# A change to a kernel

A Trainium2 kernel in Tile. Each change is traced through the code before it is run; then its result is given, and at the end why.

## The inputs

From the reference program:

~~~python
D_MODEL = 1024
BATCH = 1
SEQ = 256
DEPTH = 2
DEC_BATCH = 8
DEC_SEQ = 8
PAST_LEN = 2048
PAGE_SIZE = 128
N_MIXERS = 2
N_LAYERS_A = (DEPTH + 1) // 2
N_LAYERS_B = DEPTH // 2
EPS = 1e-6
D_A = 2 * D_MODEL
G_A = 8
DG_A = D_A // G_A
CHUNK_A = 128
H_B = 8
DK_B = D_MODEL // 8
DV_B = 2 * D_MODEL // H_B
D_B = H_B * DV_B
QK_B = 2 * H_B * DK_B
PROJ_B = QK_B + 2 * D_B + 2 * H_B
CONV_B = 4
CHUNK_B = 64
F_BIAS_INIT = 3.0
D_FF = 2816
CONV_F = 3
kernel_name = "hybrid_gmlp_mlstm_convffn_step"
_drawn_inputs = setup_inputs
def setup_inputs(seed: int = 0) -> dict:
    key = jax.random.key(seed)
    ks = jax.random.split(key, 32)
    def nrm(k, shape, scale):
        return jax.random.normal(k, shape, jnp.float32) * scale
    return {
        "x_prompt": nrm(ks[0], (BATCH, SEQ, D_MODEL), 1.0),
        "x_sample": nrm(ks[1], (DEC_BATCH, DEC_SEQ, D_MODEL), 1.0),
        "state_mlstm_C": nrm(ks[2], (N_LAYERS_B, DEC_BATCH, H_B, DK_B, DV_B), 0.1),
        "state_mlstm_n": nrm(ks[3], (N_LAYERS_B, DEC_BATCH, H_B, DK_B), 0.5),
        "state_mlstm_m": nrm(ks[4], (N_LAYERS_B, DEC_BATCH, H_B), 1.0),
        "state_mlstm_conv": nrm(ks[5], (N_LAYERS_B, DEC_BATCH, CONV_B - 1, QK_B), 1.0),
        "state_ffn_conv": nrm(ks[6], (DEPTH, DEC_BATCH, CONV_F - 1, D_FF), 1.0),
        "norm_mix_g": 1.0 + nrm(ks[7], (DEPTH, D_MODEL), 0.02),
        "norm_ffn_g": 1.0 + nrm(ks[8], (DEPTH, D_MODEL), 0.02),
        "final_norm_g": 1.0 + nrm(ks[9], (D_MODEL,), 0.02),
        "a_w_in": nrm(ks[10], (N_LAYERS_A, D_MODEL, 2 * D_A), D_MODEL ** -0.5),
        "a_ln_g": 1.0 + nrm(ks[11], (N_LAYERS_A, D_A), 0.02),
        "a_ln_b": nrm(ks[12], (N_LAYERS_A, D_A), 0.02),
        "a_w_s": nrm(ks[13], (N_LAYERS_A, G_A, CHUNK_A, CHUNK_A), CHUNK_A ** -0.5),
        "a_b_s": 1.0 + nrm(ks[14], (N_LAYERS_A, G_A, CHUNK_A), 0.1),
        "a_w_out": nrm(ks[15], (N_LAYERS_A, D_A, D_MODEL), D_A ** -0.5),
        "b_w_in": nrm(ks[16], (N_LAYERS_B, D_MODEL, PROJ_B), D_MODEL ** -0.5),
        "b_conv_w": nrm(ks[17], (N_LAYERS_B, CONV_B, QK_B), CONV_B ** -0.5),
        "b_conv_b": nrm(ks[18], (N_LAYERS_B, QK_B), 0.02),
        "b_bias_i": nrm(ks[19], (N_LAYERS_B, H_B), 0.1),
        "b_bias_f": F_BIAS_INIT + nrm(ks[20], (N_LAYERS_B, H_B), 0.5),
        "b_gn_g": 1.0 + nrm(ks[21], (N_LAYERS_B, D_B), 0.02),
        "b_w_out": nrm(ks[22], (N_LAYERS_B, D_B, D_MODEL), D_B ** -0.5),
        "f_w_up": nrm(ks[23], (DEPTH, D_MODEL, 2 * D_FF), D_MODEL ** -0.5),
        "f_conv_w": nrm(ks[24], (DEPTH, CONV_F, D_FF), CONV_F ** -0.5),
        "f_conv_b": nrm(ks[25], (DEPTH, D_FF), 0.02),
        "f_w_down": nrm(ks[26], (DEPTH, D_FF, D_MODEL), D_FF ** -0.5),
    }
def setup_inputs(seed=0):
    import zlib
    import numpy as np
    out = dict(_drawn_inputs(seed))
    spreads = {}
    factors = {'final_norm_g': 2.845, 'a_ln_g': 2.909, 'a_ln_b': 2.906, 'b_gn_g': 6.943, 'f_conv_b': 3.72}
    for name, (base, spread) in spreads.items():
        noise = np.random.default_rng([zlib.crc32(name.encode()), seed]).standard_normal(out[name].shape)
        drawn = base * np.exp(spread * noise) if base else spread * noise
        out[name] = __import__('jax').numpy.asarray(drawn.astype(out[name].dtype))
    for name, factor in factors.items():
        out[name] = (out[name] * factor).astype(out[name].dtype)
    return out
~~~

## The kernel

This version passes the check below. Parts that the changes do not touch are left out, as marked.

~~~python
from contextlib import ExitStack, contextmanager
import numpy as np
import concourse.bass as bass
import concourse.bacc as bacc
import concourse.tile as tile
from concourse import mybir
from concourse.bass_utils import run_bass_kernel_spmd
F32 = mybir.dt.float32
F32R = mybir.dt.float32r
AF = mybir.ActivationFunctionType
ALU = mybir.AluOpType
MULT, ADD, SUB, MAX = ALU.mult, ALU.add, ALU.subtract, ALU.max
P = 128
EPS = 1e-6
TP = 256
NB, NS = 8, 8
T = TP + NB * NS
D = 1024
KD = D // P
DA = 2048
KA = DA // P
NH = 8
# ... lines 23 to 25 left out
KF = DFF // P
CW = DV + 2
HV = 160
V_MIX, V_FFN, V_FIN, V_GN, V_LG, V_LB, V_CB, V_FB, V_FW, V_CW = 0, 16, 32, 40, 56, 72, 88, 104, 148, 280
NVEC = V_CW + 64
# ... lines 31 to 34 left out
def weave(t):
    return t.rearrange("p (a b) -> p b a", a=2)
def weave_v(t):
    return t[:, :, :CW // 2].rearrange("p a b -> p b a")
class Net:
    def __init__(self, nc, tc, I, O):
        self.nc, self.tc, self.I, self.O = nc, tc, I, O
# ... lines 42 to 51 left out
    def mm(self, out, lhsT, rhs, start, stop, skip=False):
        self.pin(self.nc.tensor.matmul(out, lhsT, rhs, start=start, stop=stop, skip_group_check=skip))
    def tr(self, out, in_, ident):
        self.pin(self.nc.tensor.transpose(out, in_, ident))
    def mm3(self, out, ah, al, bh, bl, start, stop):
        self.mm(out, ah, bh, start, False)
        self.mm(out, ah, bl, False, False)
        self.mm(out, al, bh, False, stop)
    def weights(self):
        I = self.I
        q = []
        def add(w, b, *groups, k0=0):
            for kn in groups:
                q.append((w, b, k0, kn))
                k0 += kn
        add(I["a_wv"], 0, 4)
        add(I["a_wv"], 4, 4)
        add(I["a_wv"], 0, 4, k0=4)
        for b in range(1, 4):
            add(I["a_wv"], b, 4, 4)
        add(I["a_wv"], 4, 4, k0=4)
        for b in range(5, 16):
            add(I["a_wv"], b, 8)
        for b in range(16):
            add(I["a_win"], b, 8)
        for b in range(KD):
            add(I["a_wo"], b, 8, 8)
        def ffn(l):
            for b in range(2 * KF):
                add(I["f_up"][l], b, 8)
# ... lines 82 to 88 stand in the diff
                if (h, r) == (NH - 1, 4):
                    for k0, n in ((8, 4), (12, 2)):
                        for b in (0, 1):
                            add(I["b_wo"], b, n, k0=k0)
                add(I["b_win"], 6 * h + r, 8)
                for b in self.EARLY_OUT.get((h, r), ()):
                    add(I["b_wo"], b, 8)
        add(I["b_wo"], 2, 6, k0=8)
        add(I["b_wo"], (0, 1, 2), 6, k0=14)
        for b in range(3, KD):
            add(I["b_wo"], b, 8, k0=8)
        ffn(1)
        self.wq = q
        self.loaded, self.halved, self.used = [], [], 0
# ... lines 103 to 105 left out
    def prefetch(self, n, m):
        nc = self.nc
        while len(self.loaded) < min(n, len(self.wq)):
            w, b, k0, kn = self.wq[len(self.loaded)]
            raw = self.wraw.tile([P, 8, P], F32, tag="raw", name="raw")
            if isinstance(b, tuple):
                n = kn // len(b)
                for j, m_ in enumerate(b):
                    self.last_load = nc.sync.dma_start(raw[:, j * n:j * n + n, :], w[m_, :, k0:k0 + n, :])
            else:
                for j, z in ((0, 2), (2, 4)) if len(self.loaded) < 2 else ((0, kn),):
                    self.last_load = self.hold(nc.sync.dma_start(raw[:, j:z, :], w[b, :, k0 + j:k0 + z, :]))
            self.loaded.append(raw)
        while len(self.halved) < min(m, len(self.wq)):
            i = len(self.halved)
            raw, kn = self.loaded[i], self.wq[i][3]
# ... lines 122 to 133 stand in the diff
                    self.hold(nc.vector.tensor_copy(wh[:, a, :], raw[:, a, :]))
                    self.x_parts(0)
                for c in (a, z)[not i:]:
                    self.last_split = self.hold(nc.scalar.copy(wh[:, c, :], raw[:, c, :]))
                for c in (a, z):
                    self.last_low = self.hold(nc.vector.tensor_tensor(wl[:, c, :], raw[:, c, :], wh[:, c, :].bitcast(F32), op=SUB))
                self.halved.append((wh, wl))
                continue
            self.last_split = self.hold(nc.scalar.copy(wh[:, :kn, :], raw[:, :kn, :]))
            self.last_low = nc.vector.tensor_tensor(wl[:, :kn, :], raw[:, :kn, :], wh[:, :kn, :].bitcast(F32), op=SUB)
            self.hold(self.last_low)
            self.halved.append((wh, wl))
    @contextmanager
    def behind_split(self):
        with self.tc.issue_after(self.last_split.ins), self.tc.issue_after(self.last_low.ins):
            yield
    def take(self):
        i = self.used
        self.prefetch(i + 1 + self.AHEAD, i + 1 + self.SPLIT_AHEAD)
        self.used += 1
        wl = self.halved[i]
        self.halved[i] = None
        return wl, self.wq[i][3]
    def chunk(self, ps, rhs, first, last, part=None, mid=None):
        if part is None:
            (wh, wl), kn = self.take()
        else:
# ... lines 161 to 168 stand in the diff
                    self.mm(ps[:, :T], wh[:, k, :], xl, False, False)
                if sweep:
                    self.mm(ps[:, :T], wl[:, k, :], xh, False, last and k == kn - 1)
    def block(self, kt, rhs, ps=None, mid=None):
        if ps is None:
            ps = self.psm.tile([P, 512], F32, tag="pm", name="pm")
        done = 0
        while done < kt:
            kn = self.wq[self.used][3]
            self.chunk(ps, lambda k: rhs(done + k), done == 0, done + kn == kt, mid=mid)
            done += kn
        return ps
    def natural(self, ps, xs, hooks, k):
        while k < KD:
            for f in hooks.get(k, ()):
                f()
            (wh, wl), kn = self.take()
            if self.used <= 2:
                h, l, xx = self.xh[:, 0, :], self.xl[:, 0, :], xs[:, 0, :]
                parts = [[x[:, j:j + 2, :].rearrange("p a b -> p b a") for j in (0, 2)] for x in (wh, wl)]
                for j in (0, 1):
                    for ts, x, w in (((0, 1), h, 0), ((0, 1), l, 0), ((0, 1), h, 1), ((2,), xx, 0), ((2,), xx, 1)):
                        for t in ts:
                            self.mm(ps[t][:, j * TP:(j + 1) * TP], x[:, t * P:(t + 1) * P] if t < 2 else x, parts[w][j],
                                    j == 0 and w == 0 and x is not l, False, skip=True)
                return
            for j in range(0, kn, 4):
                w, u = [x[:, j:j + 4, :].rearrange("p (c a) b -> p c b a", a=2) for x in (wh, wl)]
                h0, h1 = self.xh[:, k, :P], self.xh[:, k, P:TP]
                l0, l1 = self.xl[:, k, :P], self.xl[:, k, P:TP]
                a, z = k == 0, k == KD - 1
                for t, x, y, st, sp in ((0, h0, w, a, False), (1, h1, w, a, False), (0, l0, w, False, False),
                                        (1, l1, w, False, False), (2, xs[:, k, :], w, a, False), (0, h0, u, False, z),
                                        (1, h1, u, False, z), (2, xs[:, k, :], u, False, z)):
                    self.mm(ps[t], x, y, st, sp, skip=True)
                k += 1
    def vec(self, c):
        return self.xv[:, c:c + 1] if c < 16 else self.vecs[:, c:c + 1]
    def norm_block(self, m, gcol):
        nc = self.nc
        x, h, l = self.xT[:, m, :], self.xh[:, m, :], self.xl[:, m, :]
        if gcol != V_MIX:
# ... lines 211 to 213 left out
        self.hold(nc.vector.scalar_tensor_tensor(l, x, g, h.bitcast(F32), op0=MULT, op1=SUB))
    def square_block(self, m, keep=False):
        nc = self.nc
        x = self.xT[:, m, :]
# ... lines 218 to 220 left out
        else:
            self.sq = self.tp.tile([P, T], F32, tag="sq", name="sq", bufs=2)
            self.sq_made = nc.scalar.activation(self.sq, x, AF.Square)
            if not keep:
                self.acc_made = nc.vector.tensor_tensor(self.acc, self.acc, self.sq, op=ADD)
    def tokens(self, a, t):
        return a[:, (0, P, T - P)[t]:(P, TP, T)[t]]
    def norm_cols(self, parts=None, twice=False):
        nc = self.nc
        parts = parts or [self.acc]
        pc = self.psa.tile([P, 512], F32, tag="pa", name="pc")
        pv = pc[:, 0:6].rearrange("p (t e) -> p t e", e=2)
        for t in range(3):
            for i, a in enumerate(parts):
                self.mm(pv[:, t, :], self.tokens(a, t), self.ones[:, :2], i == 0, i == len(parts) - 1)
        rc = self.tp.tile([P, 3], F32, tag="rc", name="rc", bufs=2)
        ms = self.tp.tile([P, 3], F32, tag="ms", name="ms", bufs=2)
        self.mean_made = nc.vector.tensor_scalar(ms, pv[:, :, 0], 1.0 / D, EPS, op0=MULT, op1=ADD)
        if twice:
            self.ms_made = nc.scalar.copy(ms[:64, 2:3], ms[64:, 2:3])
        self.rc_made = nc.gpsimd.tensor_tensor(rc, ms, self.mhalf.to_broadcast([P, 3]), op=ALU.pow)
        self.rc = rc
    def norm_row(self, split=True):
        nc = self.nc
        if not split:
            dg = self.tp.tile([P, T], F32, tag="sq", name="dg", bufs=2)
            pb = self.psa.tile([P, 512], F32, tag="pa", name="pb")
            for t, (c0, cs) in enumerate(((0, slice(0, P)), (P, slice(0, P)), (TP, slice(64, P)))):
                nc.vector.tensor_scalar(dg[:, c0:c0 + cs.stop - cs.start], self.ident[:, cs], self.rc[:, t:t + 1], None, op0=MULT)
            self.mm(pb[:, :T], self.ones, dg, True, True)
            rb = self.tp.tile([P, T], F32, tag="rb", name="rb", bufs=1)
            self.rb_made = nc.scalar.copy(rb, pb[:, :T])
            self.rb = rb
            return
        self.norm_spread(self.norm_diag())
    def norm_diag(self, vector=False):
# ... lines 257 to 263 left out
        nc.vector.tensor_tensor(rcl, self.rc, rcf, op=SUB)
# ... lines 265 to 272 left out
    def norm_spread(self, parts):
        nc = self.nc
        dh, dl = parts
        pb = self.psa.tile([P, 512], F32, tag="pa", name="pb")
        self.mm(pb[:, :T], self.onesr, dh, True, False)
        self.mm(pb[:, :T], self.onesr, dl, False, True)
        rb = self.tp.tile([P, T], F32, tag="rb", name="rb", bufs=1)
        self.rb_made = nc.scalar.copy(rb, pb[:, :T])
        self.rb = rb
    def x_rhs(self, k):
        return self.xh[:, k, :], self.xl[:, k, :]
    def residual(self, m, ps):
        x = self.xT[:, m, :]
        self.nc.vector.tensor_tensor(x, ps[:, :T], x, op=ADD)
# ... lines 287 to 290 left out
    def split_y(self, yh, yl, y):
        self.split(halves(yh), halves(yl), parity(y))
    def split(self, yh, yl, y):
        self.parts = (self.nc.scalar.copy(yh, y), self.nc.vector.tensor_tensor(yl, y, yh.bitcast(F32), op=SUB))
    def layer_a(self):
        nc, tc, I, O = self.nc, self.tc, self.I, self.O
        with tc.tile_pool(name="ya", bufs=1) as yp, tc.tile_pool(name="la", bufs=1) as lp:
# ... lines 298 to 311 left out
            def x_in(k):
                c = slice(16 + k * T, 16 + k * T + T)
                self.hold(nc.sync.dma_start(self.xv[:, c], I["xv"][:, c]))
            def x_parts(k):
                self.norm_block(k, V_MIX)
                nc.gpsimd.tensor_copy(xs[:, k, :64], self.xh[:, k, TP:T])
                nc.gpsimd.tensor_copy(xs[:, k, 64:], self.xl[:, k, TP:T])
# ... lines 319 to 324 left out
            def load_ws():
# ... lines 326 to 328 left out
                for (r, c), (_, z) in (quads, quads[::-1]):
# ... lines 330 to 332 left out
                self.pin(nc.sync.dma_start(bs, I["a_bs"].to_broadcast([P, NH, P])))
                with tc.issue_after(self.rc_made.ins):
                    nc.gpsimd.tensor_tensor(ws, ws, trit.unsqueeze(1).to_broadcast([P, NH, P]), op=MULT)
                    for r, c in quads:
                        nc.gpsimd.tensor_tensor(wss[r, :, c], wss[r, :, c], bdt[r].unsqueeze(1).to_broadcast([64, NH, 64]), op=MULT)
            def row_sums():
                wsh = lp.tile([P, NH, P], F32R, name="wsh")
                wsl = lp.tile([P, NH, P], F32R, name="wsl")
                with self.behind_split():
                    self.split(wsh, wsl, ws)
                for i in range(2):
                    pr = self.psa.tile([P, 512], F32, tag="pa", name="pr")
                    for w, a, z in ((wsh, True, False), (wsl, False, True)):
                        self.mm(pr, self.onesr, w[:, 4 * i:4 * i + 4, :].rearrange("p g t -> p (g t)"), a, z)
                    nc.scalar.copy(rsum[:, 4 * i:4 * i + 4, :].rearrange("p g t -> p (g t)"), pr)
            def group(q, hooks, k=0):
                if q not in vps:
                    pool, tag = (self.psa, "pa") if q % 2 else (self.psm, "pm")
                    vps[q] = [pool.tile([P, 512], F32, tag=tag, name="pv_a") for _ in range(3)]
                self.natural(vps[q], xs, hooks, k)
            def v_out(q):
# ... lines 354 to 357 left out
                for par, r, o in ((0, slice(64, P), slice(0, 64)), (1, slice(0, 64), slice(64, P))):
                    nc.scalar.copy(tmp[r], s4[o, :, par, :])
                    nc.vector.tensor_tensor(tmp[r], s4[r, :, par, :], tmp[r], op=ADD)
# ... lines 361 to 380 left out
            self.pin(nc.sync.dma_start(self.vecs[:, 16:], I["vecs"][:, 16:]))
            group(1, {1: (squares,), 6: (lambda: self.norm_cols(twice=True), lambda: v_out(0))}, 1)
            rows = []
            group(2, {0: (lambda: v_out(1), load_ws), 4: (lambda: rows.append(self.norm_diag()),)})
            group(3, {0: (lambda: self.norm_spread(*rows), lambda: v_out(2))})
# ... lines 386 to 388 left out
            def v_stats():
                for r, o in ((slice(64, P), slice(0, 64)), (slice(0, 64), slice(64, P))):
                    nc.scalar.copy(sts[r, 4:, :], sts[o, :4, :])
                for t in range(3):
                    nc.vector.bn_aggr(mv[:, t, :], st[:, t] if t < 2 else sts)
                nc.vector.tensor_scalar(ve, mv[:, :, 1], EPS, None, op0=ADD)
                nc.gpsimd.tensor_tensor(rs, ve, self.mhalf.to_broadcast([P, 3]), op=ALU.pow)
# ... lines 396 to 401 left out
            def gains_in(q):
# ... lines 403 to 405 left out
                for par, r in enumerate((slice(64, P), slice(0, 64))):
                    self.pin(nc.sync.dma_start(gB[r], I["a_ln_g"][par:par + 1, cs].to_broadcast([64, 512])))
                    self.pin(nc.sync.dma_start(bB[r], I["a_ln_b"][par:par + 1, cs].to_broadcast([64, 512])))
                gains.append((gB, bB))
            def v_rows(q):
# ... lines 411 to 415 left out
                nc.vector.tensor_tensor(bB, bB, gB, op=ADD)
# ... lines 417 to 419 left out
            def mix(b):
                g = b // 2
                pm = self.psa.tile([P, 512], F32, tag="pa", name="pmix")
                for t in range(2):
                    self.mm(pm[:, t * P:(t + 1) * P], v[:, t, b * P:(b + 1) * P], ws[:, g, :], True, True)
                if b % 2 == 0:
                    self.mm(pm[:, TP:TP + P], vs[:, g, :], wss[:, g, :], True, True)
                    ms[g] = pm[:, TP:TP + 64]
                    ms[g, 1] = pm[:, TP + 64:TP + P]
                sm = ms.pop((g, 1)) if b % 2 else ms.pop(g)
                b2 = lp.tile([P, 1, P], F32, tag="b2", name="b2", bufs=2)
                nc.vector.scalar_tensor_tensor(b2, rsum[:, g:g + 1, :], self.vec(V_LB + b), bs[:, g:g + 1, :], op0=MULT, op1=ADD)
                y = self.tp.tile([P, T], F32, tag="yf", name="y_a", bufs=2)
                lg = self.vec(V_LG + b)
                nc.vector.scalar_tensor_tensor(
                    y[:, :TP].rearrange("p (c t) -> p c t", c=2), pm[:, :TP].rearrange("p (c t) -> p c t", c=2), lg,
                    b2.to_broadcast([P, 2, P]), op0=MULT, op1=ADD)
                nc.vector.scalar_tensor_tensor(
                    y[:, TP:].rearrange("p (b t) -> p b t", b=NB), sm.rearrange("p (b t) -> p b t", b=NB), lg,
                    b2[:, :, :NS].to_broadcast([P, NB, NS]), op0=MULT, op1=ADD)
# ... lines 440 to 446 stand in the diff
                if b == 0:
                    row_sums()
                    v_stats()
                t = lp.tile([P, T], F32, tag="ur", name="ur", bufs=2)
                nc.vector.tensor_tensor(halves(t), parity(ps[:, :T]), halves(self.rb), op=MULT)
                u = lp.tile([P, T], F32, tag="u", name="u", bufs=6)
                nc.scalar.activation(u, t, AF.Gelu_apprx_tanh)
                us[b] = u
                if 2 <= b < 2 + len(tables):
                    with tc.issue_after(self.last_load.ins):
                        nc.sync.dma_start(*tables[b - 2])
                if b in (9, 12):
                    gains_in(b // 3 - 3)
# ... lines 460 to 468 left out
            for m in range(KD):
                self.residual_norm(m, self.block(KA, rhs), V_FFN)
                if m in (1, 3):
                    v_rows(m // 2)
    def ffn(self, l, gnext):
        nc, tc, I, O = self.nc, self.tc, self.I, self.O
        NPAD = 2 + TP + 10 * NB
        NC = NPAD - 2
        with tc.tile_pool(name=f"yf{l}", bufs=1) as yp, tc.tile_pool(name=f"lf{l}", bufs=1) as lp:
            yh = yp.tile([P, KF, T], F32R, name=f"yh_f{l}")
            yl = yp.tile([P, KF, T], F32R, name=f"yl_f{l}")
            stt = self.fst[l]
            nst = lp.tile([P, KF, 18], F32, name=f"fns{l}")
            pads = []
            for i in range(3):
                pd = lp.tile([P, NPAD], F32, name=f"fpad{l}_{i}")
                nc.gpsimd.memset(pd[:, 0:2], 0.0)
                pads.append(pd)
            gls = {}
            def conv(b, ps):
# ... lines 489 to 491 left out
                nc.vector.tensor_tensor(pd[:, 2:258], ps[:, :TP], self.rb[:, :TP], op=MULT)
                nc.vector.tensor_tensor(ps_[:, :, 2:10], ps[:, TP:T].rearrange("p (b e) -> p b e", e=8),
                                        self.rb[:, TP:].rearrange("p (b e) -> p b e", e=8), op=MULT)
# ... lines 495 to 499 left out
                for i in (1, 2):
                    nc.vector.scalar_tensor_tensor(cv, pd[:, i:i + NC], self.vec(w + i * KF), cv, op0=MULT, op1=ADD)
                gl = lp.tile([P, T], F32, tag="gl", name="fgl", bufs=4)
                nc.scalar.activation(gl[:, :TP], cv[:, :TP], AF.Gelu_apprx_tanh)
                nc.scalar.activation(gl[:, TP:].rearrange("p (b e) -> p b e", e=8),
                                     cv[:, 256:].rearrange("p (b e) -> p b e", e=10)[:, :, 2:10], AF.Gelu_apprx_tanh)
                gls[b] = gl
            def gate(b, ps):
                gl = gls.pop(b)
                y = self.tp.tile([P, T], F32, tag="yf", name="y_f", bufs=2)
                nc.vector.tensor_tensor(y, ps[:, :T], self.rb, op=MULT)
                nc.vector.tensor_tensor(y, y, gl, op=MULT)
                self.split_y(yh[:, b, :], yl[:, b, :], y)
            for i in range(KF // 2):
                b = 2 * i
                p0 = self.block(KD, self.x_rhs)
                if i == 0:
# ... lines 517 to 523 stand in the diff
                    conv(b, p0)
                    conv(b + 1, self.block(KD, self.x_rhs))
                gate(b, self.block(KD, self.x_rhs) if i else p2)
                gate(b + 1, self.block(KD, self.x_rhs))
            nc.sync.dma_start(O["f_state"][l], nst)
            rhs = lambda k: (yh[:, k, :], yl[:, k, :])
            if gnext is not None:
                for m in range(KD):
                    self.residual_norm(m, self.block(KF, rhs), gnext)
            else:
                self.final(lambda m: self.block(KF, rhs), lp)
    def final(self, block, lp):
        nc, O = self.nc, self.O
        xg = lp.tile([P, KD, T], F32, name="xg")
        def gain(m, c=slice(0, T)):
            return nc.scalar.activation(xg[:, m, c], self.xT[:, m, c], AF.Copy, scale=self.vec(V_FIN + m))
        last = KD - 1
        for m in range(last):
            self.residual(m, block(m))
            self.square_block(m)
            gain(m)
        ps = block(last)
        x = self.xT[:, last, :]
        sq = self.tp.tile([P, T], F32, tag="sq", name="sq", bufs=2)
        pcs = [self.psa.tile([P, 512], F32, tag="pa", name="pc") for _ in range(3)]
# ... lines 549 to 551 left out
        rows = {}
        def turn(t, m0, m1):
            if t not in rows:
                pool, tag = ((self.psm, "pm"), (self.psa, "pa"))[t]
                rows[t] = [pool.tile([P, 512], F32, tag=tag, name="pt") for _ in range(2)]
            for m in range(m0, m1):
                self.tr(rows[t][m // 4][:, m % 4 * P:(m % 4 + 1) * P], xg[:, m, cols[t]], self.ident)
        def power(a, z):
            nc.gpsimd.tensor_tensor(rc[:, a:z], ms[:, a:z], self.mhalf.to_broadcast([P, z - a]), op=ALU.pow)
        for t in range(3):
            self.mm(pcs[t][:, :2], self.tokens(self.acc, t), self.ones[:, :2], True, False)
        for c in cols:
            self.pin(nc.vector.tensor_tensor(x[:, c], ps[:, c], x[:, c], op=ADD))
            self.pin(nc.scalar.activation(sq[:, c], x[:, c], AF.Square))
        self.pin(gain(last, cols[0]))
        self.pin(gain(last, slice(P, T)))
        turn(0, 0, 2)
        for t in range(3):
            self.mm(pcs[t][:, :2], self.tokens(sq, t), self.ones[:, :2], False, True)
            self.pin(nc.vector.tensor_scalar(ms[:, t:t + 1], pcs[t][:, :1], 1.0 / D, EPS, op0=MULT, op1=ADD))
# ... lines 572 to 576 left out
        def out(t, a, z, make):
            b, o = a // 512, a % 512
            self.pin(make(y[:, t, a:z], rows[t][b][:, o:o + z - a], rc[:, t:t + 1]))
# ... lines 580 to 584 left out
        pb = self.psm.tile([P, 512], F32, tag="pm", name="pb")
        self.mm(pb[:, :64], rc[:, 2:3].to_broadcast([P, P]), self.ident[:, 64:], True, True)
        ys = lp.tile([P, KD, 64], F32, name="y_s")
        self.pin(nc.vector.tensor_tensor(ys, xg[:, :, TP:], pb[:, :64].unsqueeze(1).to_broadcast([P, KD, 64]), op=MULT))
        nc.sync.dma_start(O["y"][:, 2 * D:], ys)
    def layer_b(self):
        nc, tc, I, O = self.nc, self.tc, self.I, self.O
        mm, mm3 = self.mm, self.mm3
# ... lines 593 to 595 left out
        with ExitStack() as ctx:
            lp = ctx.enter_context(tc.tile_pool(name="lb", bufs=1))
            stt, mk = self.bst, self.mk
# ... lines 599 to 605 left out
            for i in range(3):
                pd = lp.tile([P, NPAD], F32, name=f"bpad{i}")
                nc.gpsimd.memset(pd[:, 0:3], 0.0)
                pads.append(pd)
# ... lines 610 to 613 left out
            def apart(x):
                return x.rearrange("p (j e) -> p j e", e=32)[:, :, :16]
            def gates(rp):
                bif, rst, selr = self.bif, self.rst, self.selr
                RS = rp.tile([P, 384], F32, name="RS")
                nc.gpsimd.memset(RS, 0.0)
                nc.gpsimd.memset(X.bitcast(F32), 0.0)
                m0 = bif[:8, 1:1 + NB]
                def row(name, n=T):
                    return rp.tile([8, n], F32, name=name)
                b, m, aM, g = [row("g" + str(i)) for i in range(4)]
                zi, az = [rp.tile([40, T], F32, name=n) for n in ("zi", "az")]
                ig, z, az = zi[:8], zi[32:], az[32:]
# ... lines 627 to 642 stand in the diff
                with tc.issue_after(first.ins):
# ... lines 644 to 652 stand in the diff
                with tc.issue_after(ln.ins):
                    nc.scalar.activation(mo[:, 0:1], bif[:8, 0:1], AF.Tanh)
                v_epi(0, 0, p1)
                state_in(0)
                low = qk_epi(0, 1, self.block(KD, self.x_rhs))
                nc.vector.tensor_tensor_scan(b, rst[32:, 0, :], az, 0.0, op0=MULT, op1=SUB)
                nc.vector.tensor_tensor(a, ig, b, op=SUB)
                nc.vector.tensor_copy(aM, a)
                nc.vector.tensor_scalar(aM[:, 0:1], a[:, 0:1], 0.0, None, op0=MAX)
                nc.vector.tensor_tensor(aM[:, TP::NS], a[:, TP::NS], m0, op=MAX)
                nc.vector.tensor_tensor_scan(M, rst[:8, 1, :], aM, -1e30, op0=ADD, op1=MAX)
                nc.vector.tensor_tensor(m, b, M, op=ADD)
                nc.gpsimd.tensor_copy(mo[:, 0:1], m[:, TP - 1:TP])
# ... lines 666 to 668 left out
                nc.vector.tensor_tensor(seg(wi[:, :64]), m0.unsqueeze(2).to_broadcast([8, NB, NS]), seg(M[:, TP:]), op=SUB)
                nc.vector.tensor_tensor(wi[:, 64:72], m0, ML, op=SUB)
                nc.scalar.activation(Xf[:, T:392], wi, AF.Exp)
                nc.sync.dma_start(I["rows"], Xf)
                nc.vector.tensor_copy(X[0:8], Xf)
                nc.vector.tensor_tensor(X[32:40], Xf, X[0:8].bitcast(F32), op=SUB)
                nc.vector.tensor_scalar(gnh, self.vecs[:, V_GN:V_GN + 16], 0.5, None, op0=MULT)
                nc.vector.tensor_scalar(g[:, :TP], a[:, :TP], M[:, TP - 1:TP], None, op0=SUB)
                nc.vector.tensor_tensor(seg(g[:, TP:]), seg(a[:, TP:]), ML.unsqueeze(2).to_broadcast([8, NB, NS]), op=SUB)
# ... lines 678 to 682 left out
                v_epi(0, 1, self.block(KD, self.x_rhs))
                state_in(0)
                o_epi(0, 0, self.block(KD, self.x_rhs))
                with tc.issue_after(low.ins):
                    ps = self.block(KD, self.x_rhs)
                pt = self.psm.tile([P, 512], F32, tag="pm", name="pt")
# ... lines 689 to 694 left out
            S = [dict() for _ in range(NH)]
            Y = {}
            def qk_epi(h, j, ps):
                s = S[h]
                blk = j * NH + h
                pd = pads[(2 * h + j) % 3]
                ps_ = pd[:, 259:].rearrange("p (b e) -> p b e", e=11)
                nc.gpsimd.tensor_copy(ps_[:, :, 0:3], stt[:, blk, :].rearrange("p (b e) -> p b e", e=3))
                nc.vector.tensor_tensor(pd[:, 3:259], ps[:, :TP], self.rb[:, :TP], op=MULT)
                nc.vector.tensor_tensor(ps_[:, :, 3:11], seg(ps[:, TP:T]), seg(self.rb[:, TP:]), op=MULT)
                nc.gpsimd.tensor_copy(nst[:, blk, 0:24].rearrange("p (b e) -> p b e", e=3), ps_[:, :, 8:11])
                nc.gpsimd.tensor_copy(nst[:, blk, 24:27], pd[:, 256:259])
                cv = lp.tile([P, NC], F32, tag="cv", name="bcv", bufs=2)
                w = V_CW + blk
                nc.scalar.activation(cv, pd[:, 0:NC], AF.Identity, scale=self.vec(w), bias=self.vec(V_CB + blk))
                for i in (1, 2, 3):
                    nc.vector.scalar_tensor_tensor(cv, pd[:, i:i + NC], self.vec(w + 16 * i), cv, op0=MULT, op1=ADD)
# ... lines 712 to 714 left out
                nc.vector.scalar_tensor_tensor(qs[:, :TP], th[:, :TP], 1.0, cv[:, :TP], op0=ADD, op1=MULT)
                tv, c_ = [x[:, 256:].rearrange("p (b e) -> p b e", e=11)[:, :, 3:11] for x in (th, cv)]
                nc.vector.scalar_tensor_tensor(seg(qs[:, TP:T]), tv, 1.0, c_, op0=ADD, op1=MULT)
# ... lines 718 to 721 left out
                if j:
                    nc.scalar.copy(qs[:, T:384], qs[:, TP:T])
                self.split(hh, ll, qs[:, :n])
                s["qk"[j]] = (qs, hh, ll)
                return self.parts[1]
            def v_epi(h, j, ps):
                vT = lp.tile([P, 384], F32, tag="vT", name="vTb", bufs=2)
                nc.scalar.copy(vT[:, :T], ps[:, :T])
                made = nc.scalar.copy(vT[:, T:384], ps[:, TP:T])
                if h == 1 and not j:
                    self.behind(S[h]["th"], made)
                S[h].setdefault("vT", []).append(vT)
            def rows_in(h):
                mb = hp.tile([P, 392], F32, tag="Mb", name="Mb", bufs=3)
                nc.sync.dma_start(mb, I["rows"][h:h + 1, :].to_broadcast([P, 392]))
                S[h]["rows"] = mb
            def scores(h):
# ... lines 739 to 741 left out
                pb = s["rows"] if h else self.psa.tile([P, 512], F32, tag="pa", name="pMb")
                sc = self.psa.tile([P, 512], F32, tag="pa", name="psc")
                mm3(sc[:, :TP], kh, kl, qh, ql, True, True)
                mm(sc[:, TP:384], k[:, P:TP], q[:, P:TP], True, True)
                mm(sc[:, 384:448], k[:, TP:384], q[:, TP:T], True, True)
                if not h:
                    mm(pb[:, :392], sel, X, True, True)
# ... lines 749 to 772 left out
                self.split(Ph[:, :384], Pl, Pf[:, :384])
                self.split(apart(Ps[:64, 0, :]), apart(Ps[:64, 1, :]), pairs(Pf[:64, 384:]))
                both = Ps.rearrange("p i (j e) -> p i j e", e=32)[:, :, :, :16]
                nc.scalar.copy(both[64:], both[:64])
                s["P"] = (Ph, Pl, dec)
            def v_nat(h):
                s = S[h]
                pv = [self.psa.tile([P, 512], F32, tag="pa", name="pv") for _ in range(2)]
# ... lines 781 to 824 left out
            def k_mask(h):
                _, _, kgs, kgz = S[h]["kg"]
# ... lines 827 to 850 left out
                num = [self.psa.tile([P, 512], F32, tag="pa", name="num") for _ in range(2)] + [s["num2"]]
# ... lines 852 to 894 left out
            def state_prompt(h):
                s = S[h]
                kgh, kgl, _, _ = s["kg"]
                pc = self.psa.tile([P, 512], F32, tag="pa", name="pCp")
# ... lines 899 to 930 left out
                    pt = self.psa.tile([P, 512], F32, tag="pa", name="phn")
# ... lines 932 to 945 left out
            with tc.tile_pool(name="rows", bufs=1) as rp:
                gates(rp)
            hp = ctx.enter_context(tc.tile_pool(name="hb", bufs=1))
# ... lines 949 to 962 left out
            for i in range(2):
                dns.append(hp.tile([P, 3], F32, name=f"dn{i}"))
                mvs.append(hp.tile([P, 3, 2], F32, name=f"mv{i}"))
            def blk():
                return self.block(KD, self.x_rhs)
            part, done = {}, {}
            def begin(m):
                new = m not in part
                if new:
                    part[m], done[m] = self.psm.tile([P, 512], F32, tag="pm", name="pm"), 8
                n = self.wq[self.used][3]
                self.chunk(part[m], lambda k: Y[done[m] + k], new, False)
                done[m] += n
            for h in range(NH):
# ... lines 977 to 979 left out
                if h:
                    qk_epi(h, 0, blk())
                    early(h, 0)
                    qk_epi(h, 1, blk())
# ... lines 984 to 986 left out
                    ps = blk()
# ... lines 988 to 993 left out
                    v_epi(h, 1, blk())
# ... lines 995 to 1000 left out
                if h == 1:
                    o_epi(h, 0, blk())
# ... lines 1003 to 1011 left out
                if h > 1 and not last:
                    o_epi(h, 0, blk())
# ... lines 1014 to 1026 left out
                if h and not last:
                    o_epi(h, 1, blk())
# ... lines 1029 to 1046 left out
            ps = blk()
# ... lines 1048 to 1054 left out
            o_epi(h, 1, self.block(KD, self.x_rhs, self.psa.tile([P, 512], F32, tag="pa", name="pm")))
# ... lines 1056 to 1058 left out
            updates.append(state_sample(h, 1, True))
            for m in range(KD):
                ps = part.get(m)
                if ps is None:
                    ps = self.block(8, lambda k: Y[8 + k])
                else:
                    if m == 0:
                        rest = self.take()[0]
# ... lines 1067 to 1072 left out
    def run(self):
        nc, tc, I, O = self.nc, self.tc, self.I, self.O
        with tc.tile_pool(name="const", bufs=1) as cp, tc.tile_pool(name="xp", bufs=1) as xp, \
                tc.tile_pool(name="wraw", bufs=4) as wraw, tc.tile_pool(name="wsp", bufs=3) as wsp, \
                tc.tile_pool(name="tp", bufs=2) as tp, \
                tc.tile_pool(name="psm", bufs=3, space=bass.MemoryType.PSUM) as psm, \
                tc.tile_pool(name="psa", bufs=5, space=bass.MemoryType.PSUM) as psa:
            self.wraw, self.wsp, self.tp, self.psm, self.psa = wraw, wsp, tp, psm, psa
            self.xv = xp.tile([P, 16 + KD * T], F32, name="xT")
            self.xT = self.xv[:, 16:].rearrange("p (k t) -> p k t", k=KD)
            self.xh = xp.tile([P, KD, T], F32R, name="xh")
            self.xl = xp.tile([P, KD, T], F32R, name="xl")
            self.vecs = cp.tile([P, NVEC], F32, name="vecs")
            self.ident = cp.tile([P, P], F32, name="ident")
            self.ones = cp.tile([P, P], F32, name="ones")
            self.mhalf = cp.tile([P, 1], F32, name="mhalf")
            self.fst = [cp.tile([P, KF, 16], F32, name=f"fst{l}") for l in range(2)]
            self.bst = cp.tile([P, 16, 24], F32, name="bst")
            self.bif = cp.tile([40, 1 + NB], F32, name="bif")
# ... lines 1092 to 1097 stand in the diff
            self.prefetch(2, 0)
            nc.vector.memset(self.mhalf, -0.5)
            warm = cp.tile([P, 1], F32, name="warm")
            nc.scalar.activation(warm, self.mhalf, AF.Gelu_apprx_tanh)
            nc.vector.memset(self.ones, 1.0)
            self.onesr = cp.tile([P, P], F32R, name="onesr")
            nc.gpsimd.memset(self.onesr.bitcast(F32), 1.0)
            pw = psa.tile([P, 512], F32, tag="pa", name="pw")
            one = nc.const_aps.tensor(1.0, [P, 512], mybir.dt.bfloat16)
# ... lines 1107 to 1112 stand in the diff
            self.low_last = False
            self.ffn(1, None)
def _blocks(w, order=None):
    K, N = w.shape
    b = w.reshape(K // P, P, N // P, P).transpose(2, 1, 0, 3)
    return np.ascontiguousarray(b if order is None else b[order])
def _cols(v):
    return v.reshape(-1, P).T
def _lay_out(i):
    a = {}
    x = np.concatenate([i["x_prompt"].reshape(TP, D), i["x_sample"].reshape(NB * NS, D)])
    a["vecs"] = np.ascontiguousarray(np.concatenate(
        [_cols(i[n]) for n in ("norm_mix_g", "norm_ffn_g", "final_norm_g", "b_gn_g", "a_ln_g", "a_ln_b", "b_conv_b", "f_conv_b",
                               "f_conv_w", "b_conv_w")], axis=1))
    a["xv"] = np.ascontiguousarray(np.concatenate([a["vecs"][:, :16], x.reshape(T, KD, P).transpose(2, 1, 0).reshape(P, KD * T)], axis=1))
    w = _blocks(i["a_w_in"][0])
    a["a_win"] = np.ascontiguousarray(w[:16])
    v = w[16:].reshape(4, 4, P, 4, 2, P).transpose(0, 3, 2, 4, 1, 5).reshape(4, 4, P, 2, 2, P, 2)
    a["a_wv"] = np.ascontiguousarray(v.transpose(0, 1, 2, 3, 4, 6, 5).reshape(16, P, 8, P))
    a["a_wo"] = _blocks(i["a_w_out"][0])
    ws = i["a_w_s"][0]
    a["a_ws"] = np.ascontiguousarray(ws.transpose(2, 0, 1))
    a["a_wss"] = np.ascontiguousarray(np.tile(ws[:, :NS, :NS].transpose(2, 0, 1), (NB, 1, NB)))
    a["a_bs"] = i["a_b_s"].reshape(1, NH, P)
    for n in ("a_ln_g", "a_ln_b"):
        a[n] = np.ascontiguousarray(i[n].reshape(NH, 2, P).transpose(1, 0, 2)).reshape(2, NH * P)
    order = []
    for p in range(KF // 2):
        order += [2 * p, 2 * p + 1, KF + 2 * p, KF + 2 * p + 1]
    a["f_up"] = np.stack([_blocks(i["f_w_up"][l], order) for l in range(2)])
    a["f_dn"] = np.stack([_blocks(i["f_w_down"][l]) for l in range(2)])
    a["f_state"] = np.ascontiguousarray(i["state_ffn_conv"].reshape(2, 16, KF, P).transpose(0, 3, 2, 1))
    order = []
    for h in range(NH):
# ... lines 1147 to 1157 stand in the diff
    a["b_if"][32:, 0] = i["b_bias_f"][0]
    a["b_state"] = np.ascontiguousarray(i["state_mlstm_conv"][0].reshape(24, 16, P).transpose(2, 1, 0))
    C = i["state_mlstm_C"][0]
    n = i["state_mlstm_n"][0]
    c0 = np.zeros((NH, P, NB, CW), C.dtype)
    c0[..., :DV] = C.transpose(1, 2, 0, 3)
    c0[..., DV] = n.transpose(1, 2, 0)
    a["C0"] = c0
    f = np.float32
    a["ident"] = np.eye(P, dtype=f)
    s = np.arange(P)
    a["trit"] = (s[:, None] <= s[None, :]).astype(f)
    q = np.arange(64)
    a["bdt"] = ((q[:, None] // NS == q[None, :] // NS) & (q[:, None] <= q[None, :])).astype(f)
    seg = np.zeros((40, 2, T), f)
# ... lines 1173 to 1177 left out
    sel = np.zeros((P, P), f)
    sel[[0, 32]] = 1.0
    a["sel"] = sel
    b, q = np.arange(NB), s // 32
    m = (s[:, None] % 32) // NS == b[None, :] % 4
    a["blk"] = (m & ((q[:, None] < 2) | (q[:, None] == 2 + b[None, :] // 4))).astype(f)
    return a
_OUTS = dict(y=(P, KD * T), chunk_v=(2, 64, NH * P), f_state=(2, P, KF, 18), b_state=(P, 16, 27), Cp=(NH, P, CW),
             Cs=(NH, P, NB, CW), m=(8, 9))
def kernel(**inputs):
    arrays = _lay_out({k: np.asarray(v) for k, v in inputs.items()})
    nc = bacc.Bacc("TRN2", target_bir_lowering=False, num_devices=1)
    I = {k: nc.dram_tensor("in_" + k, v.shape, F32, kind="ExternalInput").ap() for k, v in arrays.items()}
    I["rows"] = nc.dram_tensor("rows", (NH, 392), F32).ap()
# ... lines 1192 to 1196 left out
    c = np.ascontiguousarray
    y = np.concatenate([o["y"][:, :D], o["y"][:, D:2 * D], o["y"][:, 2 * D:].reshape(P, KD, T - TP).transpose(2, 1, 0).reshape(T - TP, D)])
    fs = o["f_state"].transpose(0, 3, 2, 1).reshape(2, 18, DFF)
    bs = o["b_state"].transpose(2, 1, 0).reshape(27, DA)
    return (c(y[:TP]).reshape(1, TP, D), c(y[TP:]).reshape(NB, NS, D),
            c(o["Cp"][:, :, :DV]).reshape(1, 1, NH, DK, DV), c(o["Cp"][:, :, DV]).reshape(1, 1, NH, DK), c(o["m"][:, 0]).reshape(1, 1, NH),
            c(bs[24:]).reshape(1, 1, 3, DA), c(fs[:, 16:]).reshape(2, 1, 2, DFF),
            c(o["chunk_v"].reshape(2, 64, NH, P).transpose(1, 2, 0, 3)).reshape(1, NB, NS, DA),
            c(o["Cs"][..., :DV].transpose(2, 0, 1, 3)).reshape(1, NB, NH, DK, DV), c(o["Cs"][..., DV].transpose(2, 0, 1)).reshape(1, NB, NH, DK),
            c(o["m"][:, 1:].T).reshape(1, NB, NH),
            c(bs[:24]).reshape(1, NB, 3, DA), c(fs[:, :16]).reshape(2, NB, 2, DFF))
~~~

## The check

Each version is built for the chip and then run in the instruction-level simulator with its race detector on. The run must end, and the outputs must be finite and agree with the reference within bounds. A version can fail by a data race, a semaphore race, a deadlock, NaN or inf, wrong values, a read of memory that it has not written, or a refusal by the build. The simulator fills memory that was never written with NaN and refuses most reads of bytes that still belong to an earlier tile. Tile gives a tile its slot at its first write; tiles of one tag take their slots in the order in which the code first writes them, while other ready work may be reordered; a deadlock over slots is found when the kernel is built.

## Change 1, to the kernel above

~~~diff
--- before.py
+++ after.py
@@ -82,7 +82,6 @@
             for b in range(KD):
                 add(I["f_dn"][l], b, 8, 7, 7)
         ffn(0)
-        add(I["b_wg"], 0, 8)
         for h in range(NH):
             for r in range(6):
                 r = (0, 2, 1, 3, 4, 5)[r] if h == 0 else r
@@ -122,12 +121,6 @@
             self.loaded[i] = None
             wh = self.wsp.tile([P, 8, P], F32R, tag="wh", name="wh")
             wl = self.wsp.tile([P, 8, P], F32R, tag="wl", name="wl")
-            if self.wq[i][0] is self.I["b_wg"]:
-                nc.scalar.copy(wh[:, :, 64:], raw[:, :, 64:])
-                nc.scalar.copy(wl[:, :, :64], raw[:, :, :64])
-                nc.vector.tensor_tensor(wl[:, :, 64:], raw[:, :, 64:], wh[:, :, 64:].bitcast(F32), op=SUB)
-                self.halved.append((None, wl))
-                continue
             if i < 2:
                 a, z = slice(0, 2), slice(2, 4)
                 if not i:
@@ -161,8 +154,9 @@
             (wh, wl), kn = part
         for sweep in ((0, 1) if self.low_last else (2,)):
             for k in range(kn):
-                if mid and k == mid[0] and sweep != 1:
-                    mid[1]()
+                for k_, s_, do in mid or ():
+                    if k == k_ and (s_ == sweep or sweep == 2):
+                        do()
                 xh, xl = [weave(x) for x in rhs(k)]
                 if sweep != 1:
                     self.mm(ps[:, :T], wh[:, k, :], xh, first and k == 0, False)
@@ -440,7 +434,7 @@
                 nc.vector.tensor_tensor(y, y, us.pop(b), op=MULT)
                 self.split_y(yh[:, b, :], yl[:, b, :], y)
             tables = ((self.fst[0], I["f_state"][0]), (self.bst, I["b_state"]), (self.rst, I["seg"]), (self.selr, I["sel"]),
-                      (self.bif, I["b_if"]), (self.mk, I["blk"]), (self.fst[1], I["f_state"][1]))
+                      (self.bif, I["b_if"]), (self.gate, I["b_wg"]), (self.mk, I["blk"]), (self.fst[1], I["f_state"][1]))
             mixed = 0
             for b in range(16):
                 ps = self.block(KD, self.x_rhs)
@@ -517,7 +511,7 @@
                     self.norm_cols()
                     p1 = self.block(KD, self.x_rhs)
                     rows = self.norm_diag()
-                    p2 = self.block(KD, self.x_rhs, mid=(2, lambda: self.norm_spread(rows)))
+                    p2 = self.block(KD, self.x_rhs, mid=((2, 0, lambda: self.norm_spread(rows)),))
                     conv(b, p0)
                     conv(b + 1, p1)
                 else:
@@ -627,16 +621,20 @@
                 Xf = row("Xf", 392)
                 a, M = RS[0:8, 0:T], Xf[:, 0:T]
                 wi = row("wi", 72)
-                pg = self.psm.tile([P, 512], F32, tag="pm", name="pg")
-                (_, wg), _ = self.take()
-                for k in range(KD):
-                    mm(pg[:, :T], wg[:, k, :], weave(self.xh[:, k, :]), k == 0, False)
-                    mm(pg[:, :T], wg[:, k, :], weave(self.xl[:, k, :]), False, k == KD - 1)
-                gr = rp.tile([64, T], F32, name="gr")
-                nc.scalar.copy(gr, pg[64:, :T])
-                gr_made = nc.vector.tensor_tensor(gr, pg[:64, :T], gr, op=ADD)
+                pg = self.psa.tile([P, 512], F32, tag="pa", name="pg")
+                pz = self.psa.tile([P, 512], F32, tag="pa", name="pz")
+                grh, grl = [rp.tile([P, T], F32R, name=n) for n in ("grh", "grl")]
+                def shares():
+                    for k in range(0, KD, 4):
+                        for j in range(4):
+                            mm(pg[32 * j:32 * j + 32, :T], self.wg[:, k + j, :], self.xT[:, k + j, :], k == 0, k > 0, skip=True)
+                    self.split(grh, grl, pg[:, :T])
+                def add_up():
+                    for g_ in (grh, grl):
+                        mm(pz[:, :T], self.gsum, g_, g_ is grh, g_ is grl)
                 with tc.issue_after(self.acc_made.ins):
-                    p0 = self.block(KD, self.x_rhs, mid=(2, lambda: self.norm_cols(twice=True)))
+                    p0 = self.block(KD, self.x_rhs, mid=((0, 1, shares), (0, 1, lambda: self.norm_cols(twice=True))))
+                gr_made = self.parts[1]
                 self.behind(gr_made, self.mean_made)
                 with tc.issue_after(self.ms_made.ins):
                     first = nc.scalar.copy(sel, selr)
@@ -644,9 +642,9 @@
                     nc.scalar.activation(mo[:, 0:1], bif[:8, 0:1], AF.Softplus)
                 rows = self.norm_diag(True)
                 with tc.issue_after(self.sq_made.ins):
-                    p1 = self.block(KD, self.x_rhs, mid=(6, lambda: self.norm_spread(rows)))
+                    p1 = self.block(KD, self.x_rhs, mid=((3, 0, add_up), (2, 1, lambda: self.norm_spread(rows))))
                 state_in(0)
-                nc.vector.tensor_tensor(zi, gr[:40], self.rb[:40, :], op=MULT)
+                nc.vector.tensor_tensor(zi, pz[:40, :T], self.rb[:40, :], op=MULT)
                 qk_epi(0, 0, p0)
                 nc.vector.tensor_scalar(zi, zi, bif[:, 0:1], None, op0=ADD)
                 ln = nc.scalar.activation(az, z, AF.Softplus, scale=-1.0)
@@ -1092,6 +1090,9 @@
             self.rst = cp.tile([40, 2, T], F32, name="rst")
             self.selr = cp.tile([P, P], F32, name="selr")
             self.mk = cp.tile([P, NB], F32, name="mk")
+            self.gate = cp.tile([P, 2 * P], F32, name="gate")
+            self.wg = cp.tile([P, KD, 32], F32, name="wg")
+            self.gsum = cp.tile([P, P], F32R, name="gsum")
             self.weights()
             self.strict = True
             self.hold(nc.sync.dma_start(self.xv[:, :16 + T], I["xv"][:, :16 + T]))
@@ -1107,6 +1108,11 @@
             for i in range(7):
                 self.mm(pw, one[:, :P], one, True, True)
             self.layer_a()
+            raw = self.gate[:, :P].rearrange("p (k e) -> p k e", e=16)
+            nc.gpsimd.memset(self.wg[:, :, 16:], 0.0)
+            gain = self.vecs[:, V_MIX + 8:V_MIX + 16]
+            nc.vector.tensor_tensor(self.wg[:, :, :16], raw, gain.unsqueeze(2).to_broadcast([P, KD, 16]), op=MULT)
+            nc.scalar.copy(self.gsum, self.gate[:, P:])
             self.ffn(0, V_MIX + 8)
             self.low_last = True
             self.layer_b()
@@ -1147,11 +1153,11 @@
         order += [h, NH + h, 16 + 2 * h, 17 + 2 * h, 32 + 2 * h, 33 + 2 * h]
     w = i["b_w_in"][0]
     a["b_win"] = _blocks(w[:, :48 * P], order)
-    g = np.zeros((KD, P, P), w.dtype)
-    for c in (0, 64):
-        g[:, :, c:c + 8] = w[:, 48 * P:48 * P + 8].reshape(KD, P, 8)
-        g[:, :, c + 32:c + 40] = w[:, 48 * P + 8:].reshape(KD, P, 8)
-    a["b_wg"] = np.ascontiguousarray(g.transpose(1, 0, 2))[None]
+    g = np.zeros((P, 2 * P), w.dtype)
+    g[:, :P] = w[:, 48 * P:].reshape(KD, P, 16).transpose(1, 0, 2).reshape(P, P)
+    for r in range(P):
+        g[r, P + r % 8 + 32 * (r // 8 % 2)] = 1.0
+    a["b_wg"] = g
     a["b_wo"] = _blocks(i["b_w_out"][0])
     a["b_if"] = np.zeros((40, 1 + NB), w.dtype)
     a["b_if"][:8] = np.concatenate([i["b_bias_i"].T, i["state_mlstm_m"][0].T], axis=1)
~~~

### Trace

1. The diff, hunk by hunk.
- `weights`: the one-chunk entry `add(I["b_wg"], 0, 8)` leaves the stream.
- `prefetch`: the special split for `b_wg` goes, with its writes to half of a `wh`/`wl` pair.
- `chunk`: `mid` becomes a tuple of `(k, sweep, do)`.
- `layer_a` tables: `(self.gate, I["b_wg"])` is inserted, so there are eight DMAs.
- `ffn`: `mid=((2, 0, ...),)`.
- `gates`, first part: `pg` moves from tag `pm` to `pa`; `pz` (`pa`), `grh` and `grl` are new; `shares` and `add_up` are new.
- `gates`, second part: two callbacks in the p1 block; `zi` reads `pz[:40, :T]`.
- `run`, allocation: `gate` [128, 256], `wg` [128, 8, 32], `gsum` [128, 128].
- `run`, after `layer_a`: a memset of half of `wg`, a product of `raw` and `gain` into the other half, a copy into `gsum`.
- `_lay_out`: `b_wg` becomes [128, 256].

2. Does removing the stream entry leave a `take` unmatched? The old `(_, wg), _ = self.take()` in `gates` is removed as well, so p0 now takes the first `b_win` block. The stream keeps its alignment. No `halved` entry of the form `(None, wl)` remains for anyone to unpack.

3. Do the callbacks fire once each? In layer B `low_last` is True, so sweeps are 0 and 1. For p0, both entries are `(0, 1, ...)`: after eight k of sweep 0, at k = 0 of sweep 1, `shares` runs and then `norm_cols`. For p1, `add_up` runs at sweep 0, k = 3, and `norm_spread` at sweep 1, k = 2. In `ffn(1)` `low_last` is set False, so the sweep is 2 and `sweep == 2` accepts the entry at k = 2. The b_win and f_up entries there have kn = 8, so each block is one chunk and nothing fires twice.

4. The tables: `if 2 <= b < 2 + len(tables)` covers b = 2 to 9, one table each, inside the 16 blocks. `gate` is loaded at b = 7, whole: both sides are [128, 256] F32. The later reads of `self.gate` are therefore of written bytes.

5. The layout: `raw` views 128 columns as k = 8 by e = 16, which matches `reshape(KD, P, 16).transpose(1, 0, 2)`. In `gsum`, row r = 32j + e selects column e for e below 8 and 32 + e − 8 for e from 8 to 15. Rows with e from 16 to 31 also have ones, but there `wg[:, :, 16:]` is zero. So input gates reach rows 0–7 and forget gates rows 32–39, as `zi[:8]` and `zi[32:]` expect.

6. Do the four groups in bank `pg` clear each other's bits? For k = 0, j = 0 to 3, each matmul has start True and writes partitions 32j to 32j+31; for k = 4, the same four have start False. The Trainium skill's PSUM page says that on this chip the cleared region is the bank over the quadrants written. Each j owns one whole quadrant, so the second trip adds to the first. All 128 rows are written before `self.split(grh, grl, pg[:, :T])`. Each matmul has K = 128 and row position 0, so these are not different row tiles meeting in one bank.

7. Is `xT` in the same column order as `weave(xh)`? `residual` adds `ps` straight to `xT`. `split_y` stores `parity(y)` into `halves(yh)`, and `weave` undoes exactly that, so `ps` of the FFN output is in token order, and so is `xT`. The permutation of `xh` in `norm_block` is in left-out lines, but `shares` reads `xT` unpermuted and `rb` multiplies in token order. This closes.

8. Slots: `pa` has five. First writes go `pg`, `pc` (norm_cols), `pz`, `pb`. `pg` is released after the split, `pc` after its mean, and `pz` after `zi`. Even all four held at once fit in five, so no cycle appears over these slots. Is `pz` legal? `gsum` and both `gr` tiles are F32R written by Scalar or Vector; the two matmuls start and stop one group. `zi` has one PSUM and one SBUF input. Constants grow by 2.5 KiB per partition, and the total cannot be formed.

9. `behind(gr_made, self.mean_made)` has its body left out. `gr_made` is now `self.parts[1]`, the Vector low part of the split in `shares`; `norm_cols` does not touch `parts`. Neither instruction depends on the other's data, so one edge between them makes no cycle from printed lines.

10. Who writes what the new `wg` product reads? The line is `gain = self.vecs[:, V_MIX + 8:V_MIX + 16]`, with `V_MIX` = 0, so columns 8 to 15 of the tile `vecs`. The printed load of that tile is `self.vecs[:, 16:], I["vecs"][:, 16:]`, columns 16 upward only. Columns 0 to 15 come to the chip in another tile: `a["xv"]` begins with `a["vecs"][:, :16]`, and `self.xv[:, :16 + T]` is loaded from it.

11. Could columns 8 to 15 of `vecs` still be filled elsewhere? `vec(c)` answers: `self.xv[:, c:c + 1] if c < 16 else self.vecs[:, c:c + 1]`. Every gain below 16 is taken from `xv`, which would be needless if `vecs` held it. All other printed reads of `vecs` are at V_GN = 40 and above or through `vec`. Left-out lines cannot be checked, but no printed line writes these columns.

12. Consequence: `vecs` is in the `const` pool, first written at its columns 16 upward, and it never shares a slot with an earlier tile. The bytes of columns 8 to 15 hold the simulator's NaN fill, not another tile's data. `raw * NaN` makes `wg[:, :, :16]` NaN for every k. `shares` carries it to `pg`, `add_up` to `pz` (0 × NaN is NaN too, so every row), then `zi`, the gates, m and every output of layer B. It does not depend on the schedule.

13. Weighing: stream, callbacks, layout, PSUM groups and slots close. The one fault is the gain read from the wrong tile, met at the Vector product right after `layer_a`. The cause is a never-written read. Since such bytes are filled with NaN while refusal applies to bytes of an earlier tile, the forecast is that it shows as NaN on the way, with a reported unwritten read as the second possibility.

Verdict before the run: it produces NaN or inf (chance of passing: 4 in 100).

### Result

The version read memory that it had not written, or went out of bounds.

~~~text
RuntimeError: Attempt to read data for sbuf tensor vecs_79 (id: 9) accessed memory that's uninitialized
~~~

## Trying a fix

Steps 10 to 12 found this fault. The message's tensor vecs is the tile that `gain` slices at columns 8 to 15, while its printed load starts at column 16. The repair has to read these gains from `self.xv`, the tile that `vec` uses for every column below 16.

~~~diff
--- before.py
+++ after.py
@@ -1111,5 +1111,5 @@
             raw = self.gate[:, :P].rearrange("p (k e) -> p k e", e=16)
             nc.gpsimd.memset(self.wg[:, :, 16:], 0.0)
-            gain = self.vecs[:, V_MIX + 8:V_MIX + 16]
+            gain = self.xv[:, V_MIX + 8:V_MIX + 16]
             nc.vector.tensor_tensor(self.wg[:, :, :16], raw, gain.unsqueeze(2).to_broadcast([P, KD, 16]), op=MULT)
             nc.scalar.copy(self.gsum, self.gate[:, P:])
~~~

The first load of `xv` covers its columns 0 to 15, and `xT` starts at column 16, so the residual updates leave the gains intact. The shape stays [128, 8], and no space is added. What remains is what the early stop hid, such as the order around `shares` and `add_up`. Steps 6 to 8 found the PSUM groups and slots sound, so a pass is likely. Chance of passing: 85 in 100.

The patched version passed the check.

The run confirms that reading the gains from `self.xv` passes the whole check; the patched version was not run on a chip. The patch cures the fault and gives up no part of the change and no overlap that the printed lines show. No other printed line slices `vecs` directly below column 16. The pass covers the change's other hunks only together, so no single one is proven by it.

## Why change 1 failed

The deciding rule, that a Vector instruction's read of unwritten SBUF bytes is refused, comes from the message; which columns are written comes from the code. The accessor `vec` sends every column below 16 to `xv`. The new line bypassed it.

A chip would be harmed too (not run): with no write of those gains, the gate weights would be multiplied by whatever SBUF held.

The trace in hindsight. The cause was right, but the predicted form was not. Steps 10 and 11 decided it by setting the read of columns 8 to 15 beside the load from column 16.

Step 13 is false: "it shows as NaN on the way"; the simulator stopped at the read itself, which the step kept only as "the second possibility". Its ground, "refusal applies to bytes of an earlier tile", is too narrow: bytes that were never written were refused as well.

Step 12 is false in "every output of layer B": `nst`, the convolution state, is copied from `pd`, made from `ps` and `self.rb`, with no gate value in it.

The result settles step 11's doubt: no left-out line had written all of those columns before the read. Step 9 rested on the left-out body of `behind`. The patched version keeps the callbacks, layout, PSUM groups and slots that steps 3 to 8 closed.

To carry over. When a change adds a direct slice of a constant tile that other code reads through an accessor, compare the slice's columns with the range the load writes and with the accessor's branches.
